# A change to a kernel

A Trainium2 kernel in Tile. Each change is traced through the code before it is run; then its result is given, and at the end why.

## The inputs

From the reference program:

~~~python
D_MODEL = 2048
BATCH = 1
SEQ = 256
DEPTH = 1
PLE_DIM = 256
R_HEADS = 16
R_HEAD = 64
R_WIDTH = R_HEADS * R_HEAD
DECAY_LORA = 64
AAA_LORA = 64
GATE_LORA = 160
R_GN_EPS = 64e-5
RWKV_COLS = 3 * R_WIDTH + DECAY_LORA + AAA_LORA + GATE_LORA
M_HEADS = 8
M_QK = 64
M_V = 128
M_WIDTH = M_HEADS * M_V
CONV_K = 4
CHUNK = 128
M_NORM_EPS = 1e-6
MLSTM_COLS = 2 * M_HEADS * M_QK + 2 * M_WIDTH + 2 * M_HEADS
GATE_COLS = 2 * D_MODEL
IN_COLS = RWKV_COLS + MLSTM_COLS + GATE_COLS
N_GROUPS = 4
EXPERTS_PER_GROUP = 8
N_EXPERTS = N_GROUPS * EXPERTS_PER_GROUP
TOP_K = 2
D_EXPERT = 512
MOE_BLOCK = 128
LN_EPS = 1e-5
ALPHA = (2 * DEPTH) ** 0.25
BETA = (8 * DEPTH) ** -0.25
kernel_name = 'hybrid_rwkv7_mlstm_hmoe_block'
F32 = jnp.float32
~~~

The reference program's inputs, by name, type and shape:

~~~text
x: float32 [1, 256, 2048]
p: float32 [1, 1, 256, 256]
w_in: float32 [1, 2048, 10544]
mu_shift: float32 [1, 3360]
w0: float32 [1, 1024]
w_w2: float32 [1, 64, 1024]
a0: float32 [1, 1024]
w_a2: float32 [1, 64, 1024]
w_g2: float32 [1, 160, 1024]
k_k: float32 [1, 1024]
k_a: float32 [1, 1024]
r_k: float32 [1, 16, 64]
lnx_w: float32 [1, 1024]
lnx_b: float32 [1, 1024]
conv_w: float32 [1, 4, 1024]
conv_b: float32 [1, 1024]
i_bias: float32 [1, 8]
f_bias: float32 [1, 8]
mh_w: float32 [1, 1024]
b_gate: float32 [1, 4096]
w_br: float32 [1, 1024, 2048]
w_bm: float32 [1, 1024, 2048]
w_out: float32 [1, 2048, 2048]
ln1_w: float32 [1, 2048]
ln1_b: float32 [1, 2048]
w_rg: float32 [1, 2048, 4]
b_rg: float32 [1, 4]
w_re: float32 [1, 2048, 32]
b_re: float32 [1, 32]
w_gate: float32 [1, 32, 2048, 512]
w_up: float32 [1, 32, 2048, 512]
w_down: float32 [1, 32, 512, 2048]
w_pg: float32 [1, 2048, 2048]
w_ple: float32 [1, 256, 2048]
ln2_w: float32 [1, 2048]
ln2_b: float32 [1, 2048]
~~~

## The kernel

This version passes the check below. Parts that the changes do not touch are left out, as marked.

~~~python
import math
from collections import deque
from contextlib import ExitStack, nullcontext
import numpy as np
import concourse.bass as bass
import concourse.tile as tile
from concourse import mybir
from concourse._compat import with_exitstack
FT = mybir.dt.float32
FR = mybir.dt.float32r
I32 = mybir.dt.int32
AF = mybir.ActivationFunctionType
OP = mybir.AluOpType
AX = mybir.AxisListType
ENG = mybir.EngineType
D = 2048
T = 256
NE = 32
ALPHA = 2.0 ** 0.25
CDEC = math.exp(-0.5)
_VEC = {}
_n = 0
# ... lines 23 to 27 left out
NVEC = _n
_CST = {}
# ... lines 30 to 35 left out
NCST = _n
class _Two(tuple):
    def __new__(cls, *parts):
        return tuple.__new__(cls, parts)
    def __getitem__(self, i):
        return tuple.__getitem__(self, i[1])
# ... lines 42 to 45 left out
    def put(name, a):
        c[:, _CST[name]:_CST[name] + a.shape[1]] = a
# ... lines 48 to 63 left out
def _selectors():
    s = np.zeros((8, 8, 128), np.float32)
    for h in range(8):
        s[h, h, :] = 1.0
    return s.reshape(8, 1024)
PG_AT = (3, 4, 5, 7, 8, 11, 12, 14, 15, 16)
RANK = [0, 1, 15, 22, 25, 16, 10, 9, 12, 5, 17, 11, 7, 8, 20, 19, 13, 3, 18, 14, 2, 26, 23, 6, 28, 4, 27, 21, 29, 24,
        30, 31]
N_32, N_64, N_96 = 17, 9, 7
NPG = 206
AHEAD = 4
SPARE = 16
LN2_POOL = (0, 2, 4, 6)
LAST_N = 3
HOOK_W = (-15, -10, -5, 1, 7, 17)
Y_M1, Y_TG = 1, 1
Y_PRO = (1, 1, 1, 2, 1, 1, 2, 2, 1, 1, 1, 1, 1, 2, 1, 2)
def _carve(t, off, *dims, p0=0, p1=128):
    n = int(np.prod(dims))
    ap = t[p0:p1, off:off + n]
    if len(dims) > 1:
        names = "abcde"[:len(dims)]
        ap = ap.rearrange("p (%s) -> p %s" % (" ".join(names), " ".join(names)),
                          **{m: d for m, d in zip(names, dims)})
    return ap
@with_exitstack
def hybrid_block(ctx: ExitStack, tc: tile.TileContext, xt, xp, vec, cst, sel8, rows, ln1c, pt, w_lora, w_rkv, w_qk,
# ... lines 91 to 93 left out
    mm = pe.matmul
    sb = ctx.enter_context(tc.tile_pool(name="sb", bufs=1))
    ps = ctx.enter_context(tc.tile_pool(name="ps", bufs=1, space=bass.MemoryType.PSUM))
    ctx.enter_context(tc.manual_schedule())
    def bank2():
        return ps.tile([128, 2, 512], FT, name="dps", tag="d", bufs=2)
    def bank():
        return ps.tile([128, 512], FT, name="mps", tag="m", bufs=4)
    def big(i, dt=FT):
        return sb.tile([128, 4096], dt, name=f"B{i}", tag=f"B{i}")
    B = [big(i, FR if i in (2, 7, 8, 9) else FT) for i in range(12)]
    M = sb.tile([128, 1024], FT, name="M")
    C = sb.tile([128, NCST - 128], FT, name="C")
    V = sb.tile([128, NVEC], FT, name="V")
    V1 = sb.tile([128, 35], FT, name="V1")
    sm = sb.tile([128, 160], FT, name="sm")
    def passing(dt=FT):
        return sb.tile([128, 1280], dt, name="R", tag="R")
    R0 = passing()
    def cst_(name, w=None, o=0):
        return C[:, _CST[name] + o:_CST[name] + o + (w or 128)]
    def v_(name, i):
        return V[:, _VEC[name] + i:_VEC[name] + i + 1]
# ... lines 117 to 140 left out
    def unit(kind, srcs, nk, ncol, mv, evac):
        u = len(units)
        units.append((kind, nk, ncol, mv, evac))
        n = 2 if kind == "T" else 1
        for k in range(0, nk, 2 * n):
            loads.append((ncol, srcs[:, k:k + 2 * n, :]))
            subs.extend([(u, k, len(loads) - 1), (u, k + n, len(loads) - 1)])
    def issue(n):
        while state["dma"] < min(n, len(loads)):
            i = state["dma"]
            ncol, src = loads[i]
            dst = wraw[i % 4][:, :src.shape[1] * ncol].rearrange("p (k n) -> p k n", n=ncol)
            sp.dma_start(dst, src)
            state["dma"] += 1
            if i in between:
                between[i]()
    def split(n):
        while state["split"] < min(n, len(subs)):
            i = state["split"]
            u, k, d = subs[i]
            w = units[u][2] * (2 if units[u][0] == "T" else 1)
            second = i > 0 and subs[i - 1][2] == d
            src, h = wraw[d % 4][:, second * w:second * w + w], wh[i % 4][:, :w]
            act.activation(h, src, AF.Copy)
            dve.tensor_tensor(wl[i % 4][:, :w], src, h.bitcast(FT), op=OP.subtract)
            if second:
                issue(d + 5)
            state["split"] += 1
    mixers, evacs, later = [], [], []
    clock = {"wait": 0}
    def empty(n=1, every=False):
        while n and evacs:
            try:
                next(evacs[0])
                n -= 1
            except StopIteration:
                evacs.pop(0)
        assert n or not evacs or not every
# ... lines 179 to 194 left out
    def drain():
        empty(100, True)
        while mixers:
            try:
                next(mixers[0])
            except StopIteration:
                mixers.pop(0)
    def run(hi):
        i = state["sub"]
        while i < len(subs) and subs[i][0] < hi:
# ... lines 205 to 223 left out
            else:
                x = mv(k)
                mh, ml = x[:, 0], x[:, 1]
                def block(tb, mh=mh, ml=ml, h=h, l=l, first=first, last=last, o=pt_):
                    o, ts_ = o[:, tb, :], slice(tb * 128, tb * 128 + 128)
                    mm(o, mh[:, ts_], h, start=first, stop=False)
                    mm(o, ml[:, ts_], h, start=False, stop=False)
                    mm(o, mh[:, ts_], l, start=False, stop=last)
# ... lines 232 to 256 left out
    Q = _carve(F1, 1560, 4, 2, 64)
    Kp = _carve(F1, 2072, 4, 2, 64)
    PR = _carve(K1, 0, 2, 4, 2, 64)
# ... lines 260 to 269 left out
    BA = _carve(K2, 0, 2, 4, 4, 64)
# ... lines 271 to 276 left out
    QK = _carve(K0, 3072, 2, 3, 128)
# ... lines 278 to 282 left out
    def total(p_, dst=None):
        dst = tmp[0] if dst is None else dst
        n = dst.shape[1]
        act.activation(dst, p_[:, :n, 256:], AF.Copy)
        dve.tensor_tensor(dst, dst, p_[:, :n, :256], op=OP.add)
        return dst
    def total_slow(p_, dst=None):
        dst = tmp[0] if dst is None else dst
        n = dst.shape[1]
        act.activation(dst, p_[:, :n, 256:], AF.Copy)
        yield
        dve.tensor_tensor(dst, dst, p_[:, :n, :256], op=OP.add)
        yield
        return dst
    def shift_mix(dst, src, mu, omu):
        act.activation(dst, src, AF.Identity, bias=0.0, scale=omu)
        dve.scalar_tensor_tensor(dst[:, 1:], src[:, :255], mu, dst[:, 1:], op0=OP.mult, op1=OP.add)
    def shift_chunks(dst, src, mu, omu):
        s = src.rearrange("p (j n) -> p j n", n=64)
        act.activation(dst, s, AF.Identity, bias=0.0, scale=omu)
        dve.scalar_tensor_tensor(dst[:, :, 1:], s[:, :, :63], mu, dst[:, :, 1:], op0=OP.mult, op1=OP.add)
        dve.scalar_tensor_tensor(dst[:, 1:, :1], s[:, :3, 63:], mu, dst[:, 1:, :1], op0=OP.mult, op1=OP.add)
    def vm(name, i):
        return v_(name, i), V1[:, _VEC[name] + i:_VEC[name] + i + 1]
# ... lines 307 to 326 left out
        def f(p_):
            t = yield from total_slow(p_)
            while free[lock] < old:
                yield
            for c in range(2):
                (shift_chunks if w == 2 else shift_mix)(dst[:, :, c] if w == 2 else dst[:, c], t[:, c],
                                                        *vm(name, 2 * g + c))
                yield
            if w == (1 if g else 2):
                mixers.append(rwkv(g))
# ... lines 337 to 373 left out
        act.activation(e1, cs, AF.Exp, scale=-0.5 * CDEC)
        dve.tensor_scalar(ss, ss, 1e-12, None, op0=OP.max)
        yield Y_PRO[5]
        act.activation(cs, cs, AF.Exp, scale=0.5 * CDEC)
# ... lines 378 to 392 left out
        by = lambda a: a.rearrange("p j c n -> p c j n")
# ... lines 394 to 430 left out
        for tb in range(2):
# ... lines 432 to 457 left out
        def turn_T():
            pz = bank()
            for j in range(4):
                pe.transpose(pz[:, 128 * j:128 * j + 128], tok(Tm, j), ident)
            act.activation(Gm.rearrange("p j c n -> p (j c n)"), pz, AF.Copy)
# ... lines 463 to 546 left out
        act.activation(rstd, rstd, AF.Sqrt, scale=1.0 / 64, bias=eps_r)
# ... lines 548 to 552 left out
        py = bank()
# ... lines 554 to 570 left out
    def squares(tb):
        dve.tensor_reduce(rstd[:, tb], ysq[:, tb], axis=AX.X, op=OP.add)
    def centre(tb):
        y = yN[:, 2 * tb:2 * tb + 2].rearrange("p j q n -> p (j q) n")
        m = mean[:, tb]
        dve.tensor_reduce(m, y, axis=AX.X, op=OP.add)
        dve.tensor_scalar(m, m, -1.0 / 64, None, op0=OP.mult)
        dve.tensor_tensor(y, y, m[:, :, None].to_broadcast([128, 4, 64]), op=OP.add)
    def square(tb):
        act.activation(ysq[:, tb], yN[:, 2 * tb:2 * tb + 2].rearrange("p j q n -> p (j q) n"), AF.Square)
# ... lines 581 to 605 left out
    def evac_qk(u):
        w = u // 2
        dst = (qT, kT)[w]
        def f(p_):
# ... lines 610 to 620 left out
            if u % 2:
                act.activation(sgq, dst, AF.Tanh, scale=0.5)
                yield
                dve.scalar_tensor_tensor(dst, sgq, 1.0, dst, op0=OP.add, op1=OP.mult)
        return f
    def evac_mv(w):
        def f(p_):
            while free["Q"] < 3:
                yield
            for tb in range(2):
                act.activation(vm_[:, tb, 4 * w:4 * w + 4, :128], p_[:, tb].rearrange("p (h n) -> p h n", h=4),
                               AF.Copy)
                yield
            if w == 0:
                pool.memset(vm_[:, :, :, 128:129], 1.0)
            else:
                mixers.append(mlstm())
        return f
    def evac_o(u):
        def f(p_):
            t = yield from total_slow(p_, so[:, 2 * u:2 * u + 2])
            act.activation(t, t, AF.Tanh, scale=0.5)
            yield
            dve.tensor_scalar(t, t, 0.5, 0.5, op0=OP.mult, op1=OP.add)
            free["o"] = u
        return f
    def mlstm():
        y8 = big(3, FR)
        ym.append(_carve(y8, 0, 8, 2, 256))
        pool.dma_start(sel.rearrange("p a b -> p (a b)"), sel8)
        pool.memset(onesr, 1.0)
        pc = bank()
        for tb in range(2):
            pe.transpose(pc[:, tb * 128:tb * 128 + 128], igfg[:, tb * 128:tb * 128 + 128], ident)
        for tb in range(2):
# ... lines 656 to 659 left out
        dve.scalar_tensor_tensor(lt1, f_, -1.0, f_, op0=OP.mult, op1=OP.max)
        act.activation(lt1, lt1, AF.Exp, scale=-1.0)
        dve.tensor_scalar(lt2, lt1, 1.0, None, op0=OP.add)
        dve.tensor_scalar(acol, lt2, -1.0, None, op0=OP.add)
# ... lines 664 to 677 left out
        for tb in range(2):
# ... lines 679 to 683 left out
        for tb in range(2):
            pe.transpose(pm[:, tb * 8:tb * 8 + 8], Mrow[:, tb * 128:tb * 128 + 128], ident[:8, :8])
        dve.tensor_tensor(mcol.rearrange("p s h -> p (s h)"), pm[:, :16],
                          acol.rearrange("p s h -> p (s h)"), op=OP.add)
        act.activation(mcol, mcol, AF.Exp, scale=-1.0)
        dve.tensor_scalar(Mrow, Mrow, -1.0, None, op0=OP.mult)
        yield 1
        held = {}
        def scores(h):
            c, n = h // 2, slice(64 * (h % 2), 64 * (h % 2) + 64)
            e = ew[h % 2]
            p0 = bank()
            held[h] = [p0]
            mm(p0[:, 256:], sel[:, h, :], Mrow, start=True, stop=True)
            mm(p0[:, :256], kT[n, c, :128], qT[n, c, :], start=True, stop=True)
            dve.tensor_scalar(e[:, :256], p0[:, 256:], gcol[:, 0, h:h + 1], 0.0, op0=OP.add, op1=OP.min)
            dve.tensor_scalar(e[:, 256:], p0[:, 384:], gcol[:, 1, h:h + 1], 0.0, op0=OP.add, op1=OP.min)
            act.activation(e, e, AF.Exp)
        def scores_late(h):
            c, n = h // 2, slice(64 * (h % 2), 64 * (h % 2) + 64)
            held[h].append(bank())
            mm(held[h][1][:, :128], kT[n, c, 128:], qT[n, c, 128:], start=True, stop=True)
        def finish(h):
            e = ew[h % 2]
            p0, p1 = held[h]
            ed = e.rearrange("p (a b) -> p a b", b=128)
            dve.tensor_tensor(ed[:, ::2, :], ed[:, ::2, :], cst_("tri")[:, None, :].to_broadcast([128, 2, 128]),
                              op=OP.mult)
            dve.scalar_tensor_tensor(e[:, :256], e[:, :256], 1.0 / 32, p0[:, :256], op0=OP.mult, op1=OP.mult)
            dve.scalar_tensor_tensor(e[:, 256:], e[:, 256:], 1.0 / 32, p1[:, :128], op0=OP.mult, op1=OP.mult)
        def values(h):
            e = ew[h % 2]
            pn = held[h][1][:, 128:386]
            mm(pn[:, :129], e[:, :128], vm_[:, 0, h, :], start=True, stop=True)
            mm(pn[:, 129:], e[:, 128:256], vm_[:, 0, h, :], start=True, stop=False)
            mm(pn[:, 129:], e[:, 256:], vm_[:, 1, h, :], start=False, stop=True)
            pn2 = pn.rearrange("p (s n) -> p s n", s=2)
            dve.scalar_tensor_tensor(den[:, :, None], pn2[:, :, 128:129], -1.0, mcol[:, :, h:h + 1], op0=OP.mult,
                                     op1=OP.max)
            dve.tensor_tensor(den[:, :, None], den[:, :, None], pn2[:, :, 128:129], op=OP.max)
            dve.reciprocal(den, den)
        def copy_out(h):
            pn2 = held.pop(h)[1][:, 128:386].rearrange("p (s n) -> p s n", s=2)
            for tb in range(2):
                act.activation(hN[:, tb, h, :], pn2[:, tb, :128], AF.Copy, scale=den[:, tb:tb + 1])
        def spread(h):
            for tb in range(2):
                dve.bn_stats(hst, hN[:, tb, h, :])
                dve.bn_aggr(hmv[:, tb, h], hst)
# ... lines 733 to 755 left out
        for h2 in range(5):
            if h2 < 4:
                for h in (2 * h2, 2 * h2 + 1):
                    for tb in range(2):
                        act.activation(hN[:, tb, h], hN[:, tb, h], AF.Identity, scale=hrstd[:, tb, h:h + 1],
                                       bias=hmean[:, tb, h:h + 1])
            if h2 == 0:
# ... lines 763 to 778 left out
    def evac_gate(u):
        def f(p_):
            t = yield from total_slow(p_, gates[u // 8][:, 2 * u % 16:2 * u % 16 + 2])
            for c in range(2):
                act.activation(t[:, c], t[:, c], AF.Tanh, scale=0.5, bias=v_("b_gate", 2 * u + c))
                yield
        return f
    fl = lambda a: a.rearrange("p c t -> p (c t)")
    ym, mix, xa = [], [], []
    def evac_br(u):
        def f(p_):
            gt, t = gates[0][:, 2 * u:2 * u + 2], (yield from total_slow(p_))
            dve.scalar_tensor_tensor(gt, gt, 1.0, t, op0=OP.add, op1=OP.mult)
        return f
    def evac_bm(u):
        def f(p_):
            if u == 0:
                mix.extend(_carve(big(i, FR), 0, 16, 256) for i in (4, 5))
                tmp[0] = M.rearrange("p (a t) -> p a t", t=256)[:, 0::3]
            t = yield from total_slow(p_)
# ... lines 799 to 803 left out
            hi = fl(mix[0][:, 2 * u:2 * u + 2])
            act.activation(hi, gr, AF.Copy, scale=0.5)
            yield
            dve.scalar_tensor_tensor(fl(mix[1][:, 2 * u:2 * u + 2]), gr, 0.5, hi.bitcast(FT), op0=OP.mult,
# ... lines 808 to 812 left out
    held, plg = [], []
    def logits(u):
        for i in range(2):
            for j in range(4):
                k = 4 * u + j
                mm(held[0][32 * j:32 * j + 32, 256 * i:256 * i + 256], wrt[:, k, 4 * i:4 * i + 32], xrT[:, k, :],
                   start=u == 0 and i == 0, stop=u == 2 and i == 1)
    def add_rows(u, tb, p_):
        x1, = xa
        o = slice(512 * u, 512 * u + 512)
        dve.scalar_tensor_tensor(x1[:, tb, o], x1[:, tb, o], ALPHA, p_[:, tb], op0=OP.mult, op1=OP.add)
    def so_far():
        cmb = _carve(rw, 612, 512)
        act.activation(cmb, held[0], AF.Copy)
        plg.append(bank2())
        for tb in range(2):
            for i, (o, n) in enumerate(((0, 32), (32, 4))):
                mm(plg[0][:, tb, o:o + n], cmb[:, 256 * i + 128 * tb:256 * i + 128 * tb + 128],
                   cst_("eye32", n, 32 - n), start=i == 0, stop=False)
    def close(p_, blocks):
        x1, = xa
        def turn_rows(tb):
            pz = held[1 + tb]
            for j in range(4):
                pe.transpose(pz[:, j * 128:j * 128 + 128], x1[:, tb, (12 + j) * 128:(12 + j) * 128 + 128], ident)
            act.activation(xrT[:, 12:, tb * 128:tb * 128 + 128], pz.rearrange("p (k t) -> p k t", k=4), AF.Copy)
        def rest_of(tb):
            for k in range(12, 16):
                mm(plg[0][:, tb, :36], xrT[:, k, tb * 128:tb * 128 + 128], wrt[:, k, :], start=False, stop=k == 15)
        def stats_of(tb):
            dve.bn_stats(stats[:, tb, 3], x1[:, tb, 1536:])
# ... lines 844 to 880 left out
    def place(i):
        if wg_[i] is None:
            wg_[i] = big(i)
        return wg_[i]
    QS = (2, 1, 0, 3)
    seq = []
    for e in (*range(NE - 2), NE - 1):
        seq += [("gu", e, q) for q in QS]
        seq += [("pg", PG_AT.index(e), 0)] if e in PG_AT else []
        seq += [("dn", e, 0), ("dn", e, 1)]
    q_acc = ("gu", 0, QS[-1])
    seq.remove(q_acc)
    seq.insert(6, q_acc)
    idle, at = deque((9, 0, 1, 2, 3, 10, 6, 5, 7, 4)), {}
    sp_count = {}
    def load(key, n, x=None, q_=None):
        kind, e, q = key
        w, sp = place(n), q_ or nc.sync
        of = lambda a, i: a[e, i] if x is None else a[bass.ds(x, 1), i].rearrange("o p f -> (o p) f")
        if kind == "pg":
            sp.dma_start(w[:, :18 * NPG], w_pg[e])
        elif kind == "gu":
            sp.dma_start(w, of((w_gu0, w_gu2)[q // 2], q % 2))
        else:
            n = 2048 if e == NE - 1 else 4096
            for o in range(0, 4096, n):
                sp.dma_start(w[:, o:o + n], of(w_dn, q)[:, o:o + n])
    def fetch(n=99):
        n = min(n, len(idle), len(seq) - len(at))
        while n:
            keys, e = [], seq[len(at)][1]
            kind = seq[len(at)][0]
            cond = kind != "pg" and e > 1
            if cond and e not in sp_count:
                sp_count.clear()
                sp_count[e] = count(e, engines=(ENG.SP,)), which(e)
            while n and len(at) < len(seq) and (seq[len(at)][0] == "pg") == (kind == "pg") and seq[len(at)][1] == e:
                key = seq[len(at)]
                at[key] = idle.popleft()
                keys.append(key)
                n -= 1
            with tc.If(sp_count[e][0] > 0) if cond else nullcontext():
                for key in keys:
                    load(key, at[key], sp_count[e][1] if cond else None)
    def release(*keys):
        idle.extend(at[key] for key in keys)
    of_ym = lambda k: ym[0][:, k]
    def u_mixed(g, *ws):
        for w in ws:
            unit("T", w_rkv[w, g], 16, 256, of_x, evac_mixed(g, w))
    def u_gt(*us):
        for u in us:
            for n in range(2):
                unit("T", w_gt[2 * u + n], 16, 256, of_x, evac_gate(2 * u + n))
# ... lines 935 to 951 left out
    for u in range(4):
        unit("T", w_o[u], 16, 256, of_x, evac_o(u))
    n_in = len(units)
    for u in range(8):
        unit("T", w_br[u], 8, 256, of_y, evac_br(u))
    n_br = len(units)
    for u in range(8):
        unit("T", w_bm[u], 8, 256, of_ym, evac_bm(u))
    n_bm = len(units)
    n_ld = len(loads)
    of_mix = lambda k: _Two(mix[0][:, k], mix[1][:, k])
    for u in range(4):
# ... lines 964 to 977 left out
    def vec_ready():
        for n, w in (("w0", 16), ("k_a", 8), ("b_gate", 32)):
            half_ = V[:, _VEC[n]:_VEC[n] + w]
            dve.tensor_scalar(half_, half_, 0.5, None, op0=OP.mult)
        dve.tensor_scalar(V1[:, :27], V[:, :27], -1.0, 1.0, op0=OP.mult, op1=OP.add)
        dve.tensor_scalar(V1[:, 27:], V[:, _VEC["k_a"]:_VEC["k_a"] + 8], -1.0, 1.0, op0=OP.mult, op1=OP.add)
    def part_x(q):
        s, d = slice(4 * q, 4 * q + 4), xm[q // 2][:, 4 * (q % 2):4 * (q % 2) + 4]
        act.activation(d[:, :, 0], xraw[:, s], AF.Copy)
        dve.tensor_tensor(d[:, :, 1], xraw[:, s], d[:, :, 0].bitcast(FT), op=OP.subtract)
# ... lines 988 to 1005 left out
    def fold(w, dst, sum_):
        dve.tensor_tensor(dst, wrt, lnc[:, w, :, None].to_broadcast([128, 16, 36]), op=OP.mult)
        dve.tensor_reduce(sum_, dst.rearrange("p k c -> p c k"), axis=AX.X, op=OP.add)
    def fold_sums():
        pz = bank()
        mm(pz[:, :36], cst_("ones"), wsum, start=True, stop=True)
        mm(pz[:, 64:100], cst_("ones"), bsum, start=True, stop=True)
        dve.tensor_copy(wsum, pz[:, :36])
        dve.tensor_tensor(brt, brt, pz[:, 64:100], op=OP.add)
# ... lines 1015 to 1017 left out
    x1 = _carve(big(8), 0, 2, 2048)
    xa.append(x1)
    for tb in range(2):
        sp.dma_start(x1[:, tb], xp[tb * 128:tb * 128 + 128, :])
    run(len(units))
    empty(100, True)
    fetch()
# ... lines 1025 to 1027 left out
    for tb in range(2):
# ... lines 1029 to 1032 left out
    for tb in range(2):
        dve.scalar_tensor_tensor(lgt[:, tb], wsum, nmu[:, tb], brt, op0=OP.mult, op1=OP.add)
    for tb in range(2):
        dve.scalar_tensor_tensor(lgt[:, tb], plg[0][:, tb, :36], mv[:, tb, 1:2], lgt[:, tb], op0=OP.mult,
                                 op1=OP.add)
    for q in range(4):
        o = slice(512 * q, 512 * q + 512)
        for tb in range(2):
            act.activation(x1[:, tb, o], x1[:, tb, o], AF.Identity, scale=mv[:, tb, 1:2], bias=nmu[:, tb])
    x1T = []
    def turn_all():
        for k0 in range(0, 16, 2):
# ... lines 1045 to 1049 left out
            for j in range(2):
# ... lines 1051 to 1053 left out
                else:
                    act.activation(x1T[0][:, k0 + j], src, AF.Identity, scale=w, bias=b)
        for k0 in range(0, 16, 4):
            for tb in range(2):
# ... lines 1058 to 1063 left out
    def ple(u):
# ... lines 1065 to 1074 left out
        for tb in range(2):
# ... lines 1076 to 1078 left out
        release(("pg", u, 0))
        if u == len(PG_AT) - 1:
            idle.append(x_at)
        fetch()
        sg = _carve(flat(xgo[0]), 0, 2, NPG)[:, :, :n]
        act.activation(sg, pp, AF.Tanh, scale=0.5)
        dve.scalar_tensor_tensor(sg, sg, 1.0, pq, op0=OP.add, op1=OP.mult)
        dve.scalar_tensor_tensor(acc[:, :, o], sg, 0.5, acc[:, :, o], op0=OP.mult, op1=OP.add)
    ro = [768]
    def rt(*dims):
        n = int(np.prod(dims))
        a = _carve(M, ro[0], *dims)
        ro[0] += n
        return a
    def first_max(src, n, top, sel_):
        tmp = rt(2, n)
        t1 = rt(2, 1)
        dve.tensor_reduce(top, src, axis=AX.X, op=OP.max)
        dve.tensor_tensor(tmp, src, top.to_broadcast([128, 2, n]), op=OP.is_equal)
        dve.tensor_tensor(tmp, tmp, cst_("io32", n)[:, None, :].to_broadcast([128, 2, n]), op=OP.mult)
        dve.tensor_reduce(t1, tmp, axis=AX.X, op=OP.min)
        dve.tensor_tensor(sel_, tmp, t1.to_broadcast([128, 2, n]), op=OP.is_equal)
# ... lines 1101 to 1114 left out
    wts, rnk = (sb.tile([128, 2, 4, 8], FT, name=n) for n in ("wts", "rnk"))
# ... lines 1116 to 1137 left out
    cnt, most = sb.tile([1, 32], I32, name="cnt"), V[0:1, 129:130].bitcast(I32)
# ... lines 1139 to 1144 left out
    def expert_weights():
        dve.tensor_reduce(gw, eg, axis=AX.X, op=OP.add)
        dve.reciprocal(gw, gw)
        dve.tensor_scalar(w1, ee, 1.0, None, op0=OP.add)
        dve.reciprocal(w1, w1)
        dve.tensor_tensor(w1, w1, gw, op=OP.mult)
        dve.tensor_tensor(w2, w1, ee, op=OP.mult)
        dve.tensor_tensor(s1, s1, w1.to_broadcast([128, 2, 8]), op=OP.mult)
        dve.tensor_tensor(s2, s2, w2.to_broadcast([128, 2, 8]), op=OP.mult)
        dve.tensor_tensor(wt12, s1, s2, op=OP.add)
        dve.tensor_tensor(wts, tall(wt12), wide(gsel), op=OP.mult)
# ... lines 1156 to 1160 left out
    def col(e):
        return RANK[e] if step["sorted"] else e
    def diagonal(dst, a):
        dve.tensor_tensor(kt, a, cst_("eye32", 32), op=OP.mult)
        dve.tensor_reduce(dst, kt, axis=AX.X, op=OP.add)
# ... lines 1166 to 1181 left out
    def sort_rows():
        pz = bank()
        for w, a in enumerate((rnk, wts)):
            for tb in range(2):
                pe.transpose(pz[:32, (2 * w + tb) * 128:(2 * w + tb) * 128 + 128], fe(a, tb), ident)
        act.activation(turned, pz[:32, :], AF.Copy)
# ... lines 1188 to 1200 left out
    xg = [_carve(B[11], 512 * n, 16, 32) for n in range(2)]
    yo_ = _carve(B[11], 1024, 512)
    SWT = _carve(B[11], 1792, 256)
    yq = _carve(B[11], 2048, 2048)
    OH = [_carve(M, 0, 2, 128), _carve(B[11], 1536, 2, 128)]
    hb = _carve(M, 768, 128)
    OHo = _carve(M, 896, 2, 32)
    OHn = _carve(M, 960, 2, 32)
    rsh = sm[:, 12:14]
    wsl, wsl2, wso = sm[:, 14:15], V1[:, 17:18], V1[:, 18:19]
    xgo = [_carve(C, _CST[n], 16, 32) for n in ("eye64", "tris")]
    hbo = [_carve(sm, 32, 128), _carve(V, 0, 128)]
    flat = lambda a: a.rearrange("p k s -> p (k s)")
    def hots(g):
        return OH[g % 2].rearrange("p s (e n) -> p s e n", e=4)
    def steps(g):
        return [(j, 4 * g - 2 + j) for j in range(4) if g or j > 1]
    def column(a, e):
        return a.rearrange("p s g e -> p s (g e)")[:, :, col(e)]
    def hot_quad(g):
        for j, e in steps(g):
            dve.tensor_tensor(hots(g)[:, :, j], column(rnk, e)[:, :, None].to_broadcast([128, 2, 32]),
                              cst_("io32", 32)[:, None, :].to_broadcast([128, 2, 32]), op=OP.is_equal)
    def first(e, pz=None):
        return pick(hots((e + 2) // 4)[:, :, (e + 2) % 4], pz=pz)
    def up_part(e, q, xs, pu):
        w = _carve(place(at["gu", e, q]), 0, 2, 4, 512)
        for k in range(4):
            for j in range(4):
                mm(pu[32 * j:32 * j + 32].rearrange("p (a f) -> p a f", a=2), xs[:, 4 * q + k, :],
                   w[:, :, k, 128 * j:128 * j + 128], start=q == QS[0] and k == 0,
                   stop=q == QS[-1] and k == 3)
    def glu(pu, dst):
        act.activation(dst, pu[:, :128], AF.Tanh, scale=0.5)
        dve.scalar_tensor_tensor(dst, dst, 1.0, pu[:, :128], op0=OP.add, op1=OP.mult)
        dve.scalar_tensor_tensor(dst, dst, 0.5, pu[:, 128:256], op0=OP.mult, op1=OP.mult)
    def turn_h(h, ph=None):
        ph = bank() if ph is None else ph
        pe.transpose(ph[:, :128], h, ident)
        act.activation(h, ph[:, :128], AF.Copy)
        return h
    def down(e, hT_, pd=None, cs=range(4)):
        pd = bank() if pd is None else pd
        for c in cs:
            w = _carve(place(at["dn", e, c // 2]), 0, 2, 2048)
            for j in range(4):
                mm(pd[32 * j:32 * j + 32, :], hT_[:, 32 * c:32 * c + 32], w[:, c % 2, 512 * j:512 * j + 512],
                   start=c == 0, stop=c == 3)
        return pd
    def weigh_group(g):
        for j, e in steps(g):
            dve.tensor_tensor(hots(g)[:, :, j], hots(g)[:, :, j],
                              column(wts, e)[:, :, None].to_broadcast([128, 2, 32]), op=OP.mult)
        pw = bank()
        for tb in range(2):
            pe.transpose(pw[:, tb * 128:tb * 128 + 128], OH[g % 2][:, tb, :], ident)
        act.activation(SWT, pw[:, :256], AF.Copy)
    def scatter(p0=0, p1=128):
        for j in range(4):
            o = slice(512 * j, 512 * j + 512)
            for tb in range(2):
                pz = bank()
                mm(pz, SWT[p0:p1, tb * 128:tb * 128 + 128], yq[p0:p1, o], start=True, stop=True)
                dve.tensor_tensor(acc[:, tb, o], acc[:, tb, o], pz, op=OP.add)
    def hot(dst, e, base, n):
        dve.tensor_scalar(rsh, column(rnk, e), float(-base), None, op0=OP.add)
        for tb in range(2):
            dve.tensor_scalar(dst[:, tb, :].rearrange("p (j n) -> p j n", j=n),
                              cst_("io32", 32)[:, None, :].to_broadcast([128, n, 32]), rsh[:, tb:tb + 1], None,
                              op0=OP.is_equal)
    def pick(oh, src=None, yo=None, pz=None):
        src = x1 if src is None else src
        yo = yo_ if yo is None else yo
        pz = bank() if pz is None else pz
        for tb in range(2):
            for j in range(4):
                mm(pz[32 * j:32 * j + 32, :], oh[:, tb, :], src[:, tb, 512 * j:512 * j + 512], start=tb == 0,
                   stop=tb == 1)
        act.activation(yo, pz, AF.Copy)
        return yo
    def turn(yo, dst):
        pz = bank()
        for i in range(4):
            pe.transpose(pz[:, 128 * i:128 * i + 128], yo[:, 128 * i:128 * i + 128], ident)
        w, b = (lnc[:, n].rearrange("p (j i) -> p i j", i=4)[:, :, :, None].to_broadcast([128, 4, 4, 32])
                for n in range(2))
        d = dst.rearrange("p (j i) s -> p i j s", i=4)
        dve.tensor_tensor(d, pz.rearrange("p (i j s) -> p i j s", i=4, s=32), w, op=OP.mult)
        dve.tensor_tensor(d, d, b, op=OP.add)
    def gather_over(e, base, dst):
        hot(OHo, e, base, 1)
        turn(pick(OHo), dst)
    def up_over(e, n, pu):
        for q in QS:
            up_part(e, q, xgo[n], pu)
        glu(pu, hbo[n])
    def hot_over(e, base, r, at=512):
        oh = _carve(r, at, 2, 128)
        hot(oh, e, base, 4)
        return oh.bitcast(FT)
    def turn_over(e, oh, ws, pw=None):
        pw = bank() if pw is None else pw
        for tb in range(2):
            pe.transpose(pw[:, tb * 128:tb * 128 + 128], oh[:, tb], ident)
        for tb in range(2):
            mm(pw[:, 256:257], oh[:, tb], column(wts, e)[:, tb:tb + 1], start=tb == 0, stop=tb == 1)
        dve.tensor_copy(ws, pw[:, 256:257])
        return pw
    def put_over(pw, r):
        act.activation(_carve(r, 1024, 256), pw[:, :256], AF.Copy)
    def weights_over(e, base, r):
        put_over(turn_over(e, hot_over(e, base, r), wsl), r)
    def scatter_over(pd, r, zs, ws=wsl):
        yh, yl, oht = _carve(r, 0, 512), _carve(r, 512, 512), _carve(r, 1024, 256)
        act.activation(yh, pd, AF.Copy, scale=ws)
        dve.scalar_tensor_tensor(yl, pd, ws, yh.bitcast(FT), op0=OP.mult, op1=OP.subtract)
        for tb in range(2):
            pz = [bank() if z is None else z for z in zs[4 * tb:4 * tb + 4]]
            for y in (yh, yl):
                for j, z in enumerate(pz):
                    q = slice(32 * j, 32 * j + 32)
                    mm(z, oht[q, tb * 128:tb * 128 + 128], y[q], start=y is yh, stop=y is yl)
            for j, z in enumerate(pz):
                o = slice(512 * j, 512 * j + 512)
                dve.tensor_tensor(acc[:, tb, o], acc[:, tb, o], z, op=OP.add)
    def rest(e, c, base, n, x):
        if base < T:
            with tc.If(c > base):
                gather_over(e, base, xgo[0])
                pu = bank()
                for q in QS:
                    at["gu", e, q] = n
                    load(("gu", e, q), n, x)
                    up_part(e, q, xgo[0], pu[:, :256])
                glu(pu, hbo[0])
                r, pd = passing(FR), bank2()[:, 0]
                turn_h(hbo[0])
                for q in range(2):
                    at["dn", e, q] = n
                    load(("dn", e, q), n, x)
                    down(e, hbo[0], pd, range(2 * q, 2 * q + 2))
                weights_over(e, base, r)
                scatter_over(pd, r, [None] * 8)
                rest(e, c, base + 32, n, x)
    def count(e, **kw):
        return nc.values_load(cnt[0:1, col(e):col(e) + 1], min_val=0, max_val=256,
                              skip_runtime_bounds_check_because="a count of 256 tokens", **kw)
    def which(e, eng=ENG.SP):
        return nc.values_load(order[RANK[e]].bitcast(I32), min_val=0, max_val=NE - 1, engines=(eng,),
                              skip_runtime_bounds_check_because="a number of an expert")
    lr = flat(xgo[0])
    lj = _carve(yq, 512, 2, 512)
    same = flat(xgo[1])[:, :128]
    statz = _carve(flat(xgo[1]), 128, 2, 4, 6)
    oh_l = OH[0]
    ar = _carve(M, 256, 512)
    wrow, idx = V1[:, 3:4], V1[:, 4:5].bitcast(I32)
    mvj, dj, sj, mrow, rrow, stj = V1[:, 5:7], V1[:, 7:8], V1[:, 8:9], V1[:, 9:10], V1[:, 10:11], V1[:, 11:17]
    def last_ready():
        pool.memset(lr, 0.0)
        for j in range(4):
            pool.dma_start(lr[32 * j:32 * j + 2], rows[:, 512 * j:512 * j + 512])
        dve.tensor_copy(same.rearrange("p (j n) -> p j n", j=4),
                        cst_("eye32", 32)[:, None, :].to_broadcast([128, 4, 32]))
    def spread_rows(ln2):
        r = passing(FR)
        rh, rl, sel = _carve(r, 0, 512), _carve(r, 512, 512), _carve(r, 1024, 2, 128)
        act.activation(rh, lr, AF.Copy)
# ... lines 1369 to 1377 left out
    def norm_all(ln2, ob):
        for tb in range(2):
# ... lines 1380 to 1384 left out
        for tb in range(2):
            dve.reciprocal(mv[:, tb, 1:2], mv[:, tb, 1:2])
        yield
        for tb in range(2):
            for u in range(4):
# ... lines 1390 to 1392 left out
                if 4 * tb + u in LN2_POOL:
                    act.activation(z, z, AF.Copy, scale=mv[:, tb, 1:2])
                    pool.tensor_tensor(z, z, ln2[:, 1, o], op=OP.add)
                else:
# ... lines 1397 to 1400 left out
    def rows_ready():
        pw = bank()
        for tb in range(2):
            mm(pw[:, :1], oh_l[:, tb, :], column(wts, NE - 1)[:, tb:tb + 1], start=tb == 0, stop=tb == 1)
        for tb in range(2):
            mm(pw[:, 1:2], oh_l[:, tb, :], cst_("row4", 1, tb), start=tb == 0, stop=tb == 1)
        dve.tensor_copy(wrow, pw[:, :1])
        dve.tensor_tensor(idx, pw[:, 1:2], cst_("tile", 1), op=OP.add)
    def rows_out(pd):
        z = _carve(passing(), 0, 512)
        dve.scalar_tensor_tensor(z, pd, wrow, ar, op0=OP.mult, op1=OP.add)
        dve.bn_stats(stj, z)
        dve.bn_aggr(mvj, stj)
        pz = bank()
# ... lines 1415 to 1418 left out
        dve.tensor_scalar(mrow, pz[:, :1], 0.25, None, op0=OP.mult)
        act.activation(rrow, pz[:, 1:2], AF.Sqrt, scale=0.25, bias=eps_l)
        dve.scalar_tensor_tensor(z, z, mrow, lj[:, 0], op0=OP.subtract, op1=OP.mult)
        dve.reciprocal(rrow, rrow)
# ... lines 1423 to 1426 left out
    def next_over(e):
        hot(OHo, e, 32, 1)
        hot(OHn, e, 64, 1)
    def rare(places):
        e = NE - 2
        oh = _carve(flat(xgo[1]), 176, 2, 128)
        c = count(e, engines=CE + (ENG.Pool,))
        with tc.If(c > 0):
            x = which(e, ENG.Pool)
            keys = [("gu", e, q) for q in QS] + [("dn", e, q) for q in range(2)]
            at.update({key: places[t % 2] for t, key in enumerate(keys)})
            hot(oh, e, 0, 4)
            turn(pick(oh[:, :, :32]), xgo[0])
            pu = bank()
            for q in QS:
                load(("gu", e, q), at["gu", e, q], x, pool)
                up_part(e, q, xgo[0], pu[:, :256])
            glu(pu, hbo[0])
            turn_h(hbo[0])
            dve.tensor_tensor(oh, oh, column(wts, e)[:, :, None].to_broadcast([128, 2, 128]), op=OP.mult)
            pw, pd = bank(), bank2()[:, 0]
            for tb in range(2):
                pe.transpose(pw[:, tb * 128:tb * 128 + 128], oh[:, tb, :], ident)
            act.activation(SWT, pw[:, :256], AF.Copy)
            for q in range(2):
                load(("dn", e, q), at["dn", e, q], x, pool)
                down(e, hbo[0], pd, range(2 * q, 2 * q + 2))
            act.activation(ar, pd, AF.Copy)
            for tb in range(2):
                for j in range(4):
                    q, o, pz = slice(32 * j, 32 * j + 32), slice(512 * j, 512 * j + 512), bank()
                    mm(pz, SWT[q, tb * 128:tb * 128 + 128], ar[q], start=True, stop=True)
                    dve.tensor_tensor(acc[:, tb, o], acc[:, tb, o], pz, op=OP.add)
            for key in keys:
                del at[key]
    def next_down():
        for key, n in early.items():
            load(key, n)
    early = {("dn", 1, i): at["gu", 0, q] for i, q in enumerate(QS[:2])}
    assert list(early) == seq[len(at):len(at) + 2]
    yo = first(0)
    turn(yo, xg[0])
    expert_weights()
    next_over(0)
    ranks()
    ln2 = None
    CE = (ENG.PE, ENG.Activation, ENG.DVE)
    for e in range(NE - 2):
        g, i = (e + 2) // 4, (e + 2) % 4
        over, more = RANK[e] < N_32, RANK[e] < N_64
        nxt = e + 1 if e < NE - 3 else NE - 1
        pu = bank2()
        if over:
            c = count(e, engines=CE if e else CE + (ENG.SP,))
            tc.mark_branch_hint_location(f"up{e}", c > 32, engines=(ENG.PE,))
            pu2 = bank2()
        for q in QS:
            up_part(e, q, xg[e % 2], pu[:, 0, :256])
            if e == 0 and q == QS[2]:
                sort_rows()
        if e == 0:
            sort()
        glu(pu[:, 0, :256], hb)
        if i == 3 and nxt < NE - 1:
            hot_quad(g + 1)
        if over:
            pz, ph = pu2[:, 1], pu[:, 0, 256:384]
            r = passing(FR)
            with tc.If(c > 32, label=f"up{e}") as few:
                if more:
                    tc.mark_branch_hint_location(f"more{e}", c > 64, engines=(ENG.PE,))
                pick(OHo, None, flat(xgo[0]))
                turn_h(hb, ph)
                turn(flat(xgo[0]), xgo[0])
                first(nxt, pz)
                oh = hot_over(e, 32, r)
                up_over(e, 0, pu[:, 1, :256])
                if more:
                    with tc.If(c > 64, label=f"more{e}"):
                        turn(pick(OHn, None, flat(xgo[1])), xgo[1])
                        up_over(e, 1, pu2[:, 0, :256])
                put_over(turn_over(e, oh, wso), r)
                turn_h(hbo[0])
                if e == 0:
                    next_down()
            with few.Else():
                if e == 0:
                    next_down()
                first(nxt, pz)
                turn_h(hb, ph)
        else:
            first(nxt)
            turn_h(hb)
        release(*(("gu", e, q) for q in (QS if e else QS[2:])))
        if e == NE - 5:
            late = idle.popleft(), idle.popleft()
        if e == 0:
            at.update(early)
            idle.remove(at[q_acc])
            acc = _carve(place(at[q_acc]), 0, 2, 2048)
            pool.memset(acc.rearrange("p s n -> p (s n)"), 0.0)
        if e == 2:
            x_at = idle.popleft()
            x1T.append(_carve(place(x_at), 0, 16, 256))
        fetch()
        turn(yo_, xg[(e + 1) % 2])
        if nxt < NE - 1 and RANK[nxt] < N_32:
            next_over(nxt)
        if i == 0:
            scatter(64 if g == 1 else 0)
        if e == 3:
            turn_all()
        if e in PG_AT:
            ple(PG_AT.index(e))
        if e == NE - 6:
            hot(oh_l, NE - 1, 0, 4)
        if e == NE - 5:
            rare(late)
            last_ready()
        if e == NE - 4:
            ln2, ob = (_carve(place(n), 0, 2, 2048) for n in late)
            rows_ready()
            spread_rows(ln2)
        if nxt == NE - 1:
            weigh_group(g)
        pd = down(e, hb)
        for j in range(4):
            act.activation(yq[32 * i:32 * i + 32, 512 * j:512 * j + 512], pd[32 * j:32 * j + 32, :], AF.Copy)
        if i == 3 and nxt < NE - 1:
            weigh_group(g)
        if over:
            with tc.If(c > 32):
                pd = down(e, hbo[0])
                if more:
                    with tc.If(c > 64):
                        turn_over(e, hot_over(e, 64, r, 0), wsl2, pu2[:, 1])
                        down(e, turn_h(hbo[1]), pu2[:, 0])
                scatter_over(pd, r, [pu[:, 0], pu[:, 1]] + [None] * 6, wso)
                if more:
                    with tc.If(c > 64):
                        put_over(pu2[:, 1], r)
                        scatter_over(pu2[:, 0], r, [None] * 8, wsl2)
        release(("dn", e, 0), ("dn", e, 1))
        fetch()
    scatter()
    e = NE - 1
    for j in range(4):
        pool.tensor_copy(lj[32 * j:32 * j + 32], ln2[32 * j:32 * j + 32, :, 512 * j:512 * j + 512])
    na = norm_all(ln2, ob)
    pul, pd = bank2()[:, 0, :256], bank()
    up_part(e, QS[0], xg[0], pul)
    next(na)
    for q in QS[1:]:
        up_part(e, q, xg[0], pul)
    for _ in range(LAST_N):
        next(na)
    glu(pul, hb)
    act.activation(sm[:, 15:16], one_c, AF.Sqrt)
    pick(oh_l[:, :, :32], acc, ar)
    turn_h(hb)
    load_most = lambda **kw: nc.values_load(most, min_val=0, max_val=256,
                                            skip_runtime_bounds_check_because="a count of 256 tokens", **kw)
    tc.mark_branch_hint_location("far", load_most(engines=(ENG.PE,)) > 96, engines=(ENG.PE,))
    list(na)
    down(e, hb, pd)
    rows_out(pd)
    with tc.If(load_most() > 96, label="far"):
        for e in range(NE):
            if RANK[e] < N_96:
                rest(e, count(e, engines=CE + (ENG.SP,)), 96, idle[0], which(e) if e > 1 else None)
        list(norm_all(ln2, ob))
        act.activation(sm[:, 15:16], one_c, AF.Sqrt)
        pick(oh_l[:, :, :32], acc, ar)
        rows_out(down(NE - 1, hb))
def _layout(i):
    f = lambda n: np.asarray(i[n])[0]
    A = np.ascontiguousarray
    perm = (16 * np.arange(128)[None, :] + np.arange(16)[:, None]).reshape(-1)
    kp = lambda w, n: A(w.reshape(n, 128, w.shape[1]).transpose(1, 0, 2))
    tiles = lambda w, c: A(np.stack([kp(w[:, o:o + c], w.shape[0] // 128) for o in range(0, w.shape[1], c)]))
    x, p, w_in = np.asarray(i["x"])[0], f("p"), f("w_in")
    a = {}
    a["xt"] = kp(x.T, 16)
    a["xp"] = A(x[:, perm])
# ... lines 1611 to 1658 left out
_INS = ["xt", "xp", "vec", "cst", "sel8", "rows", "ln1c", "pt", "w_lora", "w_rkv", "w_qk", "w_mv", "w_o", "w_gt", "lw",
        "lg1", "w_br", "w_bm", "w_out", "ifb", "w_rt", "b_rt", "w_gate", "w_up", "w_down", "w_pg"]
_OUTS = [((256, 2048), "float32")]
def kernel(**inputs):
    import numpy as _np
    import concourse.bacc as _bacc
    import concourse.tile as _tile
    from concourse import mybir as _mybir
    from concourse.bass_utils import run_bass_kernel_spmd as _run
    nc = _bacc.Bacc("TRN2", target_bir_lowering=False, num_devices=1)
    laid = _layout(inputs)
    arrays, args = {}, []
    for name in _INS:
        a = laid[name]
        arrays[f"in_{name}_dram"] = a
        args.append(nc.dram_tensor(f"in_{name}_dram", a.shape, _mybir.dt.from_np(a.dtype), kind="ExternalInput").ap())
    for i, (shape, dtype) in enumerate(_OUTS):
        dt = _mybir.dt.from_np(_np.dtype(dtype))
        args.append(nc.dram_tensor(f"out_{i}_dram", shape, dt, kind="ExternalOutput").ap())
    with _tile.TileContext(nc) as tc:
        hybrid_block(tc, *args)
    r = _run(nc, [arrays], core_ids=[0])
    got = tuple(r.results[0][f"out_{i}_dram"] for i in range(len(_OUTS)))
    return got[0].reshape(1, 256, 2048)
~~~

## The check

Each version is built for the chip and then run in the instruction-level simulator with its race detector on. The run must end, and the outputs must be finite and agree with the reference within bounds. A version can fail by a data race, a semaphore race, a deadlock, NaN or inf, wrong values, a read of memory that it has not written, or a refusal by the build. The simulator fills memory that was never written with NaN and refuses most reads of bytes that still belong to an earlier tile. Tile gives a tile its slot at its first write; tiles of one tag take their slots in the order in which the code first writes them, while other ready work may be reordered; a deadlock over slots is found when the kernel is built.

## Change 1, to the kernel above

~~~diff
--- before.py
+++ after.py
@@ -1290,10 +1290,14 @@
     def gather_over(e, base, dst):
         hot(OHo, e, base, 1)
         turn(pick(OHo), dst)
-    def up_over(e, n, pu):
+    def up_over(e, pus, nxt, pz):
         for q in QS:
-            up_part(e, q, xgo[n], pu)
-        glu(pu, hbo[n])
+            if q == QS[-1]:
+                first(nxt, pz)
+            for n, pu in enumerate(pus):
+                up_part(e, q, xgo[n], pu)
+        for n, pu in enumerate(pus):
+            glu(pu, hbo[n])
     def hot_over(e, base, r, at=512):
         oh = _carve(r, at, 2, 128)
         hot(oh, e, base, 4)
@@ -1310,16 +1314,22 @@
         act.activation(_carve(r, 1024, 256), pw[:, :256], AF.Copy)
     def weights_over(e, base, r):
         put_over(turn_over(e, hot_over(e, base, r), wsl), r)
-    def scatter_over(pd, r, zs, ws=wsl):
-        yh, yl, oht = _carve(r, 0, 512), _carve(r, 512, 512), _carve(r, 1024, 256)
+    def split_over(pd, ws, yh, yl):
         act.activation(yh, pd, AF.Copy, scale=ws)
         dve.scalar_tensor_tensor(yl, pd, ws, yh.bitcast(FT), op0=OP.mult, op1=OP.subtract)
+    def scatter_over(pd, r, zs, ws=wsl, *more):
+        sets = [(_carve(r, 1024, 256), _carve(r, 0, 512), _carve(r, 512, 512))]
+        split_over(pd, ws, *sets[0][1:])
+        for p2, ws2, oht2, yh2, yl2 in more:
+            split_over(p2, ws2, yh2, yl2)
+            sets.append((oht2, yh2, yl2))
+        steps_ = [(o, y) for o, yh, yl in sets for y in (yh, yl)]
         for tb in range(2):
             pz = [bank() if z is None else z for z in zs[4 * tb:4 * tb + 4]]
-            for y in (yh, yl):
+            for i, (oht, y) in enumerate(steps_):
                 for j, z in enumerate(pz):
                     q = slice(32 * j, 32 * j + 32)
-                    mm(z, oht[q, tb * 128:tb * 128 + 128], y[q], start=y is yh, stop=y is yl)
+                    mm(z, oht[q, tb * 128:tb * 128 + 128], y[q], start=i == 0, stop=i == len(steps_) - 1)
             for j, z in enumerate(pz):
                 o = slice(512 * j, 512 * j + 512)
                 dve.tensor_tensor(acc[:, tb, o], acc[:, tb, o], z, op=OP.add)
@@ -1497,14 +1507,20 @@
                     tc.mark_branch_hint_location(f"more{e}", c > 64, engines=(ENG.PE,))
                 pick(OHo, None, flat(xgo[0]))
                 turn_h(hb, ph)
-                turn(flat(xgo[0]), xgo[0])
-                first(nxt, pz)
                 oh = hot_over(e, 32, r)
-                up_over(e, 0, pu[:, 1, :256])
+                pus = pu[:, 1, :256], pu2[:, 0, :256]
                 if more:
-                    with tc.If(c > 64, label=f"more{e}"):
-                        turn(pick(OHn, None, flat(xgo[1])), xgo[1])
-                        up_over(e, 1, pu2[:, 0, :256])
+                    with tc.If(c > 64, label=f"more{e}") as many:
+                        pick(OHn, None, flat(xgo[1]))
+                        for n in range(2):
+                            turn(flat(xgo[n]), xgo[n])
+                        up_over(e, pus, nxt, pz)
+                    with many.Else():
+                        turn(flat(xgo[0]), xgo[0])
+                        up_over(e, pus[:1], nxt, pz)
+                else:
+                    turn(flat(xgo[0]), xgo[0])
+                    up_over(e, pus[:1], nxt, pz)
                 put_over(turn_over(e, oh, wso), r)
                 turn_h(hbo[0])
                 if e == 0:
@@ -1557,15 +1573,18 @@
         if over:
             with tc.If(c > 32):
                 pd = down(e, hbo[0])
+                zs = [pu[:, 0], pu[:, 1]] + [None] * 6
                 if more:
-                    with tc.If(c > 64):
+                    with tc.If(c > 64) as many:
+                        yh2, yl2, oht2 = (a.bitcast(FR) for a in (flat(xgo[0]), flat(xgo[1]), yo_[:, :256]))
                         turn_over(e, hot_over(e, 64, r, 0), wsl2, pu2[:, 1])
                         down(e, turn_h(hbo[1]), pu2[:, 0])
-                scatter_over(pd, r, [pu[:, 0], pu[:, 1]] + [None] * 6, wso)
-                if more:
-                    with tc.If(c > 64):
-                        put_over(pu2[:, 1], r)
-                        scatter_over(pu2[:, 0], r, [None] * 8, wsl2)
+                        act.activation(oht2, pu2[:, 1, :256], AF.Copy)
+                        scatter_over(pd, r, zs, wso, (pu2[:, 0], wsl2, oht2, yh2, yl2))
+                    with many.Else():
+                        scatter_over(pd, r, zs, wso)
+                else:
+                    scatter_over(pd, r, zs, wso)
         release(("dn", e, 0), ("dn", e, 1))
         fetch()
     scatter()
~~~

### Trace

1. The hunks, in order.
- Hunk 1: `up_over` takes a tuple of PSUM outputs, interleaves `up_part` over them per `q`, and calls `first(nxt, pz)` before the last `q`. Touches `xgo`, `hbo`, `yo_`, `pz`.
- Hunk 2: `split_over` is cut out; `scatter_over` takes extra sets and accumulates them in one group per bank of tag "m" or `zs`. Touches `r`, `acc`.
- Hunk 3: the first `If(c > 32)` gets an `If(c > 64)`/`Else` pair; `hot_over` moves ahead of `turn`; `first` moves into `up_over`.
- Hunk 4: the second `If(c > 64)` merges both scatters, with `yh2`, `yl2`, `oht2` as FR views of `xgo[0]`, `xgo[1]`, `yo_[:, :256]`.

2. Hunk 1, PSUM groups. `pus` is `pu[:, 1, :256]` and `pu2[:, 0, :256]`; `pz` is `pu2[:, 1]`; `ph` is `pu[:, 0, 256:384]`. Each `bank2()` half is 512 fp32, one bank, so these are four different banks. With `QS = (2, 1, 0, 3)`, each output starts at `q == 2, k == 0` on each quadrant `j` and stops at `q == 3, k == 3`. Does `first` between `q = 0` and `q = 3` clear bits of an open group? Its `start=tb == 0` lands in `pu2[:, 1]`. The Trainium skill, "PSUM — Partial Sum Buffer", says the clear covers only the bank holding the output, so both open groups keep their bits.

3. Hunk 1, `yo_`. `first` calls `pick(..., pz=pz)` with `yo` None, so it writes `yo_`. The gathers use `flat(xgo[n])` as `yo`, not `yo_`. Exactly one `first` is run on each path: many, its Else, the static else, `few.Else`. The reader `turn(yo_, xg[(e + 1) % 2])` follows the block. Closed.

4. Hunk 3, `hots`. `first(nxt)` reads `hots(...)` in `OH`. `hot_over(e, 32, r)` writes `r[512:768]`, and `hot` writes `rsh`. `OHn` was filled by `next_over` before the block. `OH[0]` is `M[0:256]`, `hb` is `M[768:896]`, `OHo`/`OHn` are `M[896:1024]`; nothing new overlaps. The two in-place turns: four transposes read `flat(xgo[n])` into `pz`, then DVE writes `xgo[n]` from `pz`, so the write depends on the transposes through `pz`. Tag "m" banks taken inside each nested branch (one pick, two turns; or one turn) are born and finished in that branch.

5. Hunk 2, single set. `steps_` is `[(oht, yh), (oht, yl)]`, start at `i == 0`, stop at `i == 1`: same as before. The call in `rest`, `scatter_over(pd, r, [None] * 8)`, has `more` empty. With two sets, `i` runs 0 to 3, each `z` gets four matmuls from row tile `j`, and each row tile has its own bank: `tb = 0` uses `pu[:, 0]`, `pu[:, 1]` and two new banks, `tb = 1` four new banks.

6. Hunk 4, slots of tag "m" (`bufs=4`). `pd = down(e, hbo[0])` takes one slot in the outer `If`. In many: `turn_h(hbo[1])` takes one, freed after its copy. Both `split_over` calls are traced before the `tb` loop, so the last read of `pd` on this path comes before any scatter bank. `tb = 0` needs two, `tb = 1` needs four. Here `pd` is also read in `many.Else`, so its last accessor in trace order lies in the Else, after the many branch. If its release waits for both branches to close, only three slots serve the four banks of `tb = 1`. The loop order is `i` outer, `j` inner: `z3` at `i = 0` is written before `z0` gets `i = 1`, and `z0` is freed only after the DVE add that follows its last step. Under `manual_schedule`, the TensorE matmuls stand in program order.

7. Following that through. In the old code `pd` was born and last read in the same block, and the nested `scatter_over(pu2[:, 0], r, [None] * 8, wsl2)` ran after `pd` was dead, with all four slots free. Now `pd` is born in the outer block and read only in two nested blocks. An `If` block is scheduled as one unit, and a tile's release depends on all of its accessors; the accessors of `pd` include the Else, so inside the many branch `pd` cannot be released. In the many branch at `tb = 1`: `z0`, `z1`, `z2` take the three free slots; `mm(z3, ..., start=True)` needs a fourth; `z0` to `z2` are released only after `dve.tensor_tensor(acc..., z)`, which needs matmuls `i = 1..3` that stand behind the matmul on `z3`. `pd` holds the fourth until the Else is passed. That is a cycle over slots. `zs` supplies fixed banks only for entries 0 and 1; `[None] * 6` leaves all of `tb = 1` on tag "m". `more` is true for `e = 0` (`RANK[0] = 0 < 9`), so the first expert builds this branch, whatever the counts are at run time.

8. Hunk 4, `yo_` as `oht2`. Is `yo_` live? `turn(yo_, xg[(e + 1) % 2])` consumes it earlier in the trip; the next write is `first` of the next trip. `B[11][1024:1280]` is free here.

9. Hunk 4, `xgo` as `yh2`, `yl2`. Each is 16 × 32 = 512 wide, matching `pu2[:, 0]`. After `up_over` they are dead as gathers. Other names on those bytes: `sg` in `ple` is finished before; `lr = flat(xgo[0])` and `same` are written at `e = 27` and `lr` is read at `e = 28`; `RANK[27] = 21`, `RANK[28] = 29`, `RANK[29] = 24`, all at least 17, so `over` is false there. The `oh` of `rare` falls in the same late trips, and `statz` after them. `more` holds for `e` = 0, 1, 9, 12, 13, 17, 20, 23, 25 only.

10. Operand legality. The new FR views lie on FT tiles `C` and `B[11]`. ScalarE writes `yh2` and `oht2` as FR, DVE writes `yl2` as FR and reads `yh.bitcast(FT)`; the matmul takes two FR operands from the same 32 partitions. The DVE op has one PSUM tensor input, one SBUF tensor input and a pointer scalar, all from partition 0. Whether an FR view of an FT tile is accepted, the Trainium skill does not say; no printed line decides it.

11. Values in many. `hot_over(e, 64, r, 0)` writes `r[0:256]`, transposed into `pu2[:, 1, :256]` before `split_over` overwrites `r[0:512]`; `r[1024:1280]` keeps the first one-hot since `put_over` is no longer repeated. `pu2[:, 1]` column 256 gives `wsl2`. The sum of both sets equals the two old adds.

12. Weighing. Data, groups and lifetimes close in steps 2 to 5, 8, 9 and 11. The slot cycle of step 7 does not depend on schedule or data: `pd` stays live across the many branch while four banks of a four-slot tag are needed at once. It rests on the release of `pd` falling after the `If`/`Else` pair; a release per branch would remove it. The FR views of step 10 are an open but unshown risk. The forecast is a deadlock over tag "m", found at the build.

Verdict before the run: it deadlocks (chance of passing: 30 in 100).

### Result

The version deadlocked.

~~~text
DeadlockException: Deadlock detected!
Tile mps_8398 (needed by I-8402, InstMatmult from kernel.py::1332) is waiting for a slot of tag 'm' of pool 'ps' (bufs=4); all of that tag's slots are held by mps_8323, mps_8395, mps_8396, mps_8397.
If the tiles on a line above must be live at the same time, raise bufs= for their tag or give some of them another tag.
  line 1697, in kernel: with _tile.TileContext(nc) as tc:
~~~

## Trying a fix

Step 7 found it: held mps_8323 is `pd`; mps_8395 to mps_8397 and waiting mps_8398 are the four banks of `tb = 1`, with I-8402 the first matmul on `z3`. A repair must give `pd` its birth and last read inside one branch.

~~~diff
--- before.py
+++ after.py
@@ -1573,8 +1573,8 @@
         if over:
             with tc.If(c > 32):
-                pd = down(e, hbo[0])
                 zs = [pu[:, 0], pu[:, 1]] + [None] * 6
                 if more:
                     with tc.If(c > 64) as many:
+                        pd = down(e, hbo[0])
                         yh2, yl2, oht2 = (a.bitcast(FR) for a in (flat(xgo[0]), flat(xgo[1]), yo_[:, :256]))
                         turn_over(e, hot_over(e, 64, r, 0), wsl2, pu2[:, 1])
@@ -1583,7 +1583,7 @@
                         scatter_over(pd, r, zs, wso, (pu2[:, 0], wsl2, oht2, yh2, yl2))
                     with many.Else():
-                        scatter_over(pd, r, zs, wso)
+                        scatter_over(down(e, hbo[0]), r, zs, wso)
                 else:
-                    scatter_over(pd, r, zs, wso)
+                    scatter_over(down(e, hbo[0]), r, zs, wso)
         release(("dn", e, 0), ("dn", e, 1))
         fetch()
~~~

Each path now fills its own `pd`, and both of its reads in `split_over` precede the scatter banks. All four slots of tag "m" can then serve `tb = 1`, and the merged scatter stays. The four banks fill the tag exactly, so any other bank of the tag held until they are done would deadlock again. The FR views of `C` and `B[11]`, which the deadlock may have hidden from later build stages, remain the chief risk; the repair is still more likely to pass than not. Chance of passing: 76 in 100.

The patched version was refused by the build.

~~~text
DOES NOT COMPILE: [INTERNAL_ERROR] [NCC_INLA001] Unhandled exception with message: === BIR verification failed ===
Reason: Instruction output is consumed by FP32r matmult I-8383 but is not rounded to FP32r
Instruction: I-93
Opcode: DMACopy
Instruction Source: (DMACopy: I-93)Source Kernel "kernel:"File "kernel.py",line 973
Output index: 0
Argument AP:
Access Pattern: [[1219,128],[1,1219]]
Offset: 0
Memory Location: {C_76}@SB<0,217216>(128x4876)#Internal DebugInfo: <C_76||[128, 1219]>
~~~

### A second try, on top of the first

The first fault is gone: the build now passes slot allocation, and a fault that the deadlock hid, open in step 10, shows. Matmul I-8383 consumes FP32r data from location `C_76`, whose writer I-93, a DMACopy over all 1219 columns, does not round. Hunk 4 set this off: `yh2` and `yl2` are `a.bitcast(FR)` views of `flat(xgo[n])`, carved from FT tile `C`. ScalarE's rounded write does not clear the older DMA. `oht2` repeats the slip on `B[11]`, an FT tile that `turn` also writes unrounded. A repair can give set two operands whose dtype matches their tiles. The FR tile `r` is full: 512 + 512 + 256 = 1280 columns. Plain FT operands need no rounding and no high and low split, and `scatter` already multiplies so.

~~~diff
--- before.py
+++ after.py
@@ -1321,8 +1321,8 @@
         sets = [(_carve(r, 1024, 256), _carve(r, 0, 512), _carve(r, 512, 512))]
         split_over(pd, ws, *sets[0][1:])
-        for p2, ws2, oht2, yh2, yl2 in more:
-            split_over(p2, ws2, yh2, yl2)
-            sets.append((oht2, yh2, yl2))
-        steps_ = [(o, y) for o, yh, yl in sets for y in (yh, yl)]
+        for p2, ws2, oht2, y2 in more:
+            act.activation(y2, p2, AF.Copy, scale=ws2)
+            sets.append((oht2, y2))
+        steps_ = [(o, y) for o, *ys in sets for y in ys]
         for tb in range(2):
             pz = [bank() if z is None else z for z in zs[4 * tb:4 * tb + 4]]
@@ -1577,9 +1577,9 @@
                     with tc.If(c > 64) as many:
                         pd = down(e, hbo[0])
-                        yh2, yl2, oht2 = (a.bitcast(FR) for a in (flat(xgo[0]), flat(xgo[1]), yo_[:, :256]))
+                        y2, oht2 = flat(xgo[0]), yo_[:, :256]
                         turn_over(e, hot_over(e, 64, r, 0), wsl2, pu2[:, 1])
                         down(e, turn_h(hbo[1]), pu2[:, 0])
                         act.activation(oht2, pu2[:, 1, :256], AF.Copy)
-                        scatter_over(pd, r, zs, wso, (pu2[:, 0], wsl2, oht2, yh2, yl2))
+                        scatter_over(pd, r, zs, wso, (pu2[:, 0], wsl2, oht2, y2))
                     with many.Else():
                         scatter_over(down(e, hbo[0]), r, zs, wso)
~~~

No FP32r matmul reads `C` or `B[11]` through this change any more. Each bank still gets one group, now of three matmuls: two FR ones on `r`, then one FT product of `oht2` and the weighted `y2`, which needs no low part. The slot count stays at four. The new risk is a group that mixes FP32r and FP32 matmuls; only its first starts and its last stops, and both kinds add FP32 sums. A pass is likely. Chance of passing: 84 in 100.

The patched version passed the check.

The passing run confirms both patches together; the second was not run alone, and the patched version was not run on a chip. They cure both faults for the check. "Each bank still gets one group, now of three matmuls" is true only of the two-set branch; the `Else` and `rest` keep two. The high and low split of the second set is given up. "A repair must give `pd` its birth and last read inside one branch" says too much: putting `j` outside `i` in `scatter_over` could also have mended the slots, though no run tried it. That `oht2` "repeats the slip on `B[11]`" was not shown either, since the second message names only `C`.

## Why change 1 failed

A tile is freed only after all its accessors, so a tile born outside an `If`/`Else` and read in both branches holds its slot through the whole first branch. The message does not show when the slot would be freed in the `Else`. The rule comes from the code and the first message. In the original kernel `pd` died in its birth block.

By the second message, the build refuses an FP32r matmul that it takes to consume the output of an instruction that does not round, here the DMA over all of `C`; the rounded writes that came later over the same bytes did not lift the refusal. The original scatter was protected by `r`, made by `passing(FR)`.

On a chip. The build stops while the instructions are being ordered, so no program exists and nothing reaches a chip.

The trace in hindsight. Step 7 decided it, and no later run speaks against it. The result settles the doubt of step 12: `pd` is not freed per branch. Steps 2 to 4 and 8, and the banks and the single-set order of step 5, concern code that the patched version keeps, so its simulator pass agrees with them. Its two-set branch has three steps per bank, not the four of step 5, so those four were not run. Step 10 left the FR views open; the second build settled that those on `C` are refused, no message speaks of the one on `B[11]`, and the patched version drops them all. No message shows that a run took the `c > 64` branch. Step 9 leaned on the partly left-out `ple` and `spread_rows`, and no printed line reads `same` or `statz`, so where those are read is unshown. The claim in step 7 that the first expert already builds the cycle fits `RANK[0] = 0 < 9`, but the message does not name the expert.

To carry over. When a pool tile is born outside an `If`/`Else` and read in both branches, count that tile as holding its slot throughout the first branch, add the tiles of the same tag that the branch needs live together, and compare the sum with `bufs`. When an operand becomes an FR view of an FT tile, look at every write to that tile, its DMA included.
